# A change to a kernel

A Trainium2 kernel in raw Bass. Each change is traced through the code before it is run; then its result is given, and at the end why.

## The inputs

From the reference program:

~~~python
D_MODEL = 1024
BATCH = 1
SEQ = 256
DEPTH = 1
N_META = 16
LEAD = 128
N_PAD = LEAD - N_META
M_HEADS = 4
M_HEAD_DIM = D_MODEL // M_HEADS
M_INNER = M_HEADS * M_HEAD_DIM
CONV_W = 4
CHUNK = 64
F_BIAS_LO = 3.0
F_BIAS_HI = 6.0
A_HEADS = 8
A_HEAD_DIM = D_MODEL // (2 * A_HEADS)
A_VDIM = 2 * A_HEAD_DIM
A_INNER = A_HEADS * A_VDIM
Q_BLOCK = 128
N_EXPERTS = 16
N_GROUPS = 4
EXPERTS_PER_GROUP = N_EXPERTS // N_GROUPS
TOP_K = 2
D_EXPERT = D_MODEL
DN_ALPHA = (2 * DEPTH) ** 0.25
DN_BETA = (8 * DEPTH) ** -0.25
LN_EPS = 1e-5
NEG = -1e30
SPLITS = (M_INNER, M_INNER, M_HEADS, M_HEADS, A_INNER, A_INNER, A_INNER, D_MODEL, D_MODEL)
D_IN = 7176
kernel_name = 'hybrid_mlstm_diffattn_groupmoe_block'
~~~

The reference program's inputs, by name, type and shape:

~~~text
x: float32 [1, 256, 1024]
meta_tokens: float32 [16, 1024]
ln_in_g: float32 [1024]
ln_in_b: float32 [1024]
w_in: float32 [1, 1024, 7176]
conv_w: float32 [1, 4, 1024]
conv_b: float32 [1, 1024]
wq_m: float32 [1, 4, 256, 256]
wk_m: float32 [1, 4, 256, 256]
wv_m: float32 [1, 4, 256, 256]
b_i: float32 [1, 4]
b_f: float32 [1, 4]
m_norm_g: float32 [1, 1024]
lam_q1: float32 [1, 64]
lam_k1: float32 [1, 64]
lam_q2: float32 [1, 64]
lam_k2: float32 [1, 64]
a_norm_g: float32 [1, 128]
w_branch_m: float32 [1, 1024, 1024]
w_branch_a: float32 [1, 1024, 1024]
w_out: float32 [1, 1024, 1024]
ln1_g: float32 [1, 1024]
ln1_b: float32 [1, 1024]
ln2_g: float32 [1, 1024]
ln2_b: float32 [1, 1024]
w_router: float32 [1024, 16]
router_bias: float32 [16]
w_gate_e: float32 [1, 16, 1024, 1024]
w_up_e: float32 [1, 16, 1024, 1024]
w_down_e: float32 [1, 16, 1024, 1024]
~~~

## The kernel

This version passes the check below. Parts that the changes do not touch are left out, as marked.

~~~python
import math
from contextlib import ExitStack
import concourse.bass as bass
from concourse import mybir
F32 = mybir.dt.float32
F32R = mybir.dt.float32r
I32 = mybir.dt.int32
BF16 = mybir.dt.bfloat16
ALU = mybir.AluOpType
ACT = mybir.ActivationFunctionType
AX = mybir.AxisListType
P = 128
D = 1024
KB = D // P
META = 16
T = 256
S = META + T
TT = T // P
# ... lines 19 to 22 left out
NE, NG, EPG = 16, 4, 4
# ... lines 24 to 31 left out
XM, OG, KA, QA, VA, GA, WM, GB, WA = range(9)
COLUMN = {XM: 0, OG: 1024, QA: 2056, KA: 3080, VA: 4104, GA: 5128, GB: 6152}
MATRICES = [XM, OG, "heads", KA, QA, VA, GA, WM, GB, WA, "out"]
PIECES = 2 * KB
NBUF = 4
OUT_BASE = PIECES * 9
# ... lines 38 to 53 left out
    def settle(self):
        self.eng.wait_ge(self.sem, self.base + self.n)
def build(ctx, nc, x, meta, ln_in_g, ln_in_b, w_in, conv_w, conv_b, wq, wk, wv, b_i, b_f, m_norm_g,
          lam_q1, lam_k1, lam_q2, lam_k2, a_norm_g, w_bm, w_ba, w_out, ln1_g, ln1_b, ln2_g, ln2_b,
# ... lines 58 to 68 left out
    raw = perm("raw", [P, 3, KB, D])
    split_area = top[0]
    whi = perm("whi", [P, NBUF, 4 * P], F32R)
    wlo = perm("wlo", [P, NBUF, 4 * P], F32R)
    ident = perm("ident", [P, P])
# ... lines 74 to 76 left out
    before = perm("before", [P, P])
# ... lines 78 to 113 left out
    hres = at("hres", [P, TT, D], 17408)
    F = 25600
    xt = at("xt", [P, 3, D], F)
    rows_in = at("rows_in", [P, 2, D], F + 12288)
# ... lines 118 to 139 left out
    hh = at("hh", [P, TT, D], F + 55616)
    va = at("va", [P, 3, D], F)
    qa = at("qa", [P, 2, KB, T], F + 12288)
    vat = at("vat", [P, KB, S], F + 28672)
    oall = at("oall", [P, TT, D], F + 28672)
# ... lines 145 to 158 left out
    h1 = at("h1", [P, TT, D], F)
    acc = at("acc", [P, TT, D], F + 8192)
    h1t = at("h1t", [P, KB, T], 0)
    lgt = at("lgt", [NE, T], F + 16384)
    rt = at("rt", [P, 16, TT * NE], F + 17408)
    gsb = at("gsb", [P, D], 9216)
    usb = at("usb", [P, D], 13312)
# ... lines 166 to 181 left out
    gate_x = at("gate_x", [P, KB, D], F + 31264)
    up_x = (at("up_x0", [P, 2, D], split_area + 8192 - work),
            at("up_x1", [P, 2, D], 0))
    zsb = at("zsb", [P, D], 17408)
# ... lines 186 to 189 left out
    rows1 = at("rows1", [P, 2, D], F + 23072)
    ps = nc.alloc_psum_tensor("ps", [P, 8, 512], F32)
# ... lines 192 to 195 left out
    s.x_in2 = nc.alloc_semaphore("x_in2")
    s.crow_in = nc.alloc_semaphore("crow_in")
    s.rows_in_in = nc.alloc_semaphore("rows_in_in")
    s.gb_in = nc.alloc_semaphore("gb_in")
    s.lam_in = nc.alloc_semaphore("lam_in")
    s.wif_in = nc.alloc_semaphore("wif_in")
# ... lines 202 to 208 stand in the diff
    s.consts = nc.alloc_semaphore("consts")
    s.dve = nc.alloc_semaphore("dve")
    s.act = nc.alloc_semaphore("act")
    s.pool = nc.alloc_semaphore("pool")
# ... lines 213 to 218 stand in the diff
    s.ht_t = nc.alloc_semaphore("ht_t")
    s.h_full = nc.alloc_semaphore("h_full")
    s.h_hi = nc.alloc_semaphore("h_hi")
    s.h_lo = nc.alloc_semaphore("h_lo")
    s.wif_split = nc.alloc_semaphore("wif_split")
    s.if_done = nc.alloc_semaphore("if_done")
    s.hi_ready = nc.alloc_semaphore("hi_ready")
    s.lo_ready = nc.alloc_semaphore("lo_ready")
    s.pieces_used = nc.alloc_semaphore("pieces_used")
# ... lines 228 to 274 left out
    s.ym_full = nc.alloc_semaphore("ym_full")
    s.ya_full = nc.alloc_semaphore("ya_full")
    s.merged_s = nc.alloc_semaphore("merged_s")
    s.mg_hi_s = nc.alloc_semaphore("mg_hi_s")
    s.mg_lo_s = nc.alloc_semaphore("mg_lo_s")
    s.resid_done = nc.alloc_semaphore("resid_done")
    s.var1 = nc.alloc_semaphore("var1")
# ... lines 282 to 287 stand in the diff
    s.h1t_dve = nc.alloc_semaphore("h1t_dve")
    s.logit_done = nc.alloc_semaphore("logit_done")
    s.logit_sb = nc.alloc_semaphore("logit_sb")
    s.logit_t = nc.alloc_semaphore("logit_t")
    s.router_exp = nc.alloc_semaphore("router_exp")
    s.exp_r = nc.alloc_semaphore("exp_r")
# ... lines 294 to 339 left out
    def _(sp):
        dram = {WM: w_bm[0], WA: w_ba[0], "out": w_out[0]}
        free = {KA: ("lo", 1), QA: ("lo", 2), VA: ("heads", 0), GA: ("lo", 3), WM: ("lo", 4),
                GB: ("lo", 5), WA: ("lo", 6), "out": ("lo", 7)}
        for j in range(3):
            src = meta if j == 0 else x[0, P * (j - 1):P * j, :]
            sp.dma_start(xt[0:src.shape[0], j, :], src).then_inc((s.x_in0, s.x_in1, s.x_in2)[j], 16)
        sp.wait_ge(s.x_in1, 16)
        for m, what in enumerate(MATRICES):
            if what == OG:
                sp.wait_ge(raw_in[0][0], 16)
                for j, v in enumerate((ln_in_g, ln_in_b)):
                    sp.dma_start(rows_in[:, j, :], v.partition_broadcast(P)).then_inc(s.rows_in_in, 16)
            if what == KA:
                sp.dma_start(wr[:], w_router.rearrange("(k p) e -> p k e", p=P)).then_inc(s.wr_in, 16)
                sp.dma_start(rbias[:], router_bias.partition_broadcast(P)).then_inc(s.rb_in, 16)
            if what == "heads":
                for j, w in enumerate((wq, wk, wv)):
# ... lines 358 to 360 left out
            if what in free:
                kind, done = free[what]
                if kind == "lo":
                    sp.wait_ge(s.lo_ready, PIECES * done)
                else:
                    sp.wait_ge(s.hp_done, 28)
            for q in range(4):
                if what == XM:
# ... lines 369 to 374 left out
                else:
                    src = rows_of(w_in[0, :, COLUMN[what]:COLUMN[what] + D], q)
                sp.dma_start(raw_quarter(m % 3, q), src).then_inc(raw_in[m % 3][q], 16)
        for j, (w, done) in enumerate(((w_gate, 8), (w_up, 9), (w_down, 10))):
            if j == 2:
                sp.wait_ge(s.mg_lo_s, KB)
                for q in range(4):
                    sp.dma_start(gate_x[:, 2 * q:2 * q + 2, :], rows_of(w_gate[0, 1], q)).then_inc(gate_x_in[q], 16)
            sp.wait_ge(s.lo_ready, PIECES * done)
            for q in range(4):
                sp.dma_start(raw_quarter(ESLOT[j], q), rows_of(w[0, 0], q)).then_inc(raw_in[ESLOT[j]][q], 16)
        for q, (read, n) in enumerate(((s.pieces_used, OUT_BASE + PIECES + NBUF), (s.logit_done, 1))):
            sp.wait_ge(read, n)
            sp.dma_start(up_x[q][:], rows_of(w_up[0, 1], q)).then_inc(up_x_in[q], 16)
        sp.wait_ge(s.units_ready, 1)
        def expert_rows(w, e, q):
            return w[0, bass.ds(e, 1), 256 * q:256 * q + 256, :].rearrange("e (j p) c -> p (e j) c", p=P)
        def last_block(e):
            return sp.value_load(blocks[0:1, 2, bass.ds(e, 1)], min_val=0, max_val=UNITS)
        def fetch_gate(e, odd):
            last = last_block(e - 2)
            for q in range(4):
                sp.wait_ge(s.gate_used, last * 4 + (q + 1))
                if odd:
# ... lines 399 to 401 left out
        def fetch_rest(e, odd):
            first = isinstance(e, int) and e == 1
            if not first:
                last = last_block(e - 2)
                for q in range(2):
                    sp.wait_ge(s.up_used, last * 4 + (q + 1))
                    if odd:
# ... lines 409 to 420 left out
        half = NE // 4 - 1
        with sp.Fori(0, half) as i:
# ... lines 423 to 426 left out
        with sp.Fori(half, NE // 2 - 2) as i:
# ... lines 428 to 439 left out
    def _(pool):
        own = Steps(pool, s.pool)
        for t, v in ((ident, 0.0), (late, 0.0), (ahead, 0.0), (before, 1.0), (sel, 0.0), (ones, 1.0),
# ... lines 443 to 456 left out
        own(pool.affine_select(out=ident[:], in_=ident[:], compare_op=ALU.not_equal, fill=1.0, base=0,
                               pattern=[[-1, P]], channel_multiplier=1))
        own(pool.affine_select(out=late[:], in_=late[:], compare_op=ALU.is_gt, fill=BIG, base=1,
                               pattern=[[1, P]], channel_multiplier=-1))
        own(pool.affine_select(out=ahead[:], in_=ahead[:], compare_op=ALU.is_gt, fill=-BIG, base=1,
                               pattern=[[-1, P]], channel_multiplier=1))
        own(pool.affine_select(out=before[:], in_=before[:], compare_op=ALU.is_gt, fill=0.0, base=0,
                               pattern=[[1, P]], channel_multiplier=-1))
        own(pool.affine_select(out=sel[:], in_=sel[:], compare_op=ALU.not_equal, fill=1.0, base=0,
                               pattern=[[-1, MH], [0, P]], channel_multiplier=1))
        own.settle()
        pool.drain().then_inc(s.consts, 1)
        pool.wait_ge(s.var_ready, 3)
# ... lines 470 to 482 stand in the diff
                pool.wait_ge(s.conv_sig, i * 2 + (j + 1))
                pool.tensor_tensor(xc[:, bass.ds(i * 2 + j, 1), :], xc[:, bass.ds(i * 2 + j, 1), :],
                                   csig[:, j:j + 1, :], ALU.mult).then_inc(s.xc_ready, 1)
        pool.wait_ge(s.if_done, 1)
        pool.wait_ge(s.xc_ready, KB + 2)
        pool.memset(vm[:, :, :, MD:MD + 1], 1.0).then_inc(s.vm_ones, 1)
# ... lines 489 to 497 left out
        pool.memset(qa[0:AD, 1, :, :], 0.0).then_inc(s.qa_zero, 1)
        pool.wait_ge(s.qa_zero, 2)
        pool.wait_ge(s.var8, 1)
        pool.tensor_tensor(rstd8[:], ve8[:], minus_half[:, 0:TT * MH], ALU.pow).then_inc(s.rstd8_ready, 1)
        pool.wait_ge(s.vara, 1)
        pool.tensor_tensor(rstda[:], vea[:], minus_half[:], ALU.pow).then_inc(s.rstda_ready, 1)
# ... lines 504 to 516 stand in the diff
        for t in range(TT):
            pool.wait_ge(s.fin_var, t + 1)
            pool.tensor_tensor(rstd[:, t:t + 1], ve[:, t:t + 1], minus_half[:, t:t + 1], ALU.pow).then_inc(s.fin_rstd, 1)
    @block.scalar
    def _(act):
        for r0, v in ((0, conv_w[0].rearrange("w (b c) -> (w b) c", c=P)), (32, conv_b[0].rearrange("(b c) -> b c", c=P)),
                      (40, ln_in_g.rearrange("(b c) -> b c", c=P)), (48, ln_in_b.rearrange("(b c) -> b c", c=P)),
                      (56, m_norm_g[0].rearrange("(b c) -> b c", c=P)), (64, a_norm_g),
                      (65, ln1_g[0].rearrange("(b c) -> b c", c=P)), (73, ln1_b[0].rearrange("(b c) -> b c", c=P))):
# ... lines 526 to 530 left out
        for j, v in enumerate((lam_q1, lam_q2, lam_k1, lam_k2)):
            act.dma_start(lamv[:, j, :], v[0].partition_broadcast(P)).then_inc(s.lam_in, 16)
        for k in range(KB):
            act.wait_ge(s.h_full, k + 1)
            act.copy(hi_h[:, k, :], hfull[:, k % 2, :]).then_inc(s.h_hi, 1)
        def split(section, blk, odd):
            for kh in range(2):
                if section == XM:
# ... lines 539 to 542 left out
                act.wait_ge(s.pieces_used, blk * 2 + (PIECES * section + kh + 1))
                b = 2 * odd + kh
                act.copy(whi[:, b, :].rearrange("p (k c) -> p k c", c=P), piece(section, blk, kh)).then_inc(s.hi_ready, 1)
        def evacuate(section, blk, odd):
            if section in (WM, WA):
                return
            act.wait_ge(s.pieces_used, blk * 2 + (PIECES * section + 2 + NBUF))
            src = ps[:, bank(section, odd), :]
            b1 = bass.ds(blk, 1)
            if section == XM:
                act.copy(xm[:, b1, CONV - 1:], src[:, 0:S].unsqueeze(1)).then_inc(evac[XM], 1)
            elif section == OG:
                act.activation(ot[:, b1, :], src[:, 0:T].unsqueeze(1), ACT.Sigmoid).then_inc(evac[OG], 1)
            elif section == KA:
                act.copy(ka[:, b1, :], src[:, 0:S].unsqueeze(1)).then_inc(evac[KA], 1)
            elif section == QA:
                act.mul(qa[0:AD, 0, b1, :], src[0:AD, 0:T].unsqueeze(1), AD ** -0.5)
                act.mul(qa[AD:P, 1, b1, :], src[AD:P, 0:T].unsqueeze(1), AD ** -0.5).then_inc(evac[QA], 1)
            elif section == VA:
                act.copy(vat[:, b1, :], src[:, 0:S].unsqueeze(1)).then_inc(evac[VA], 1)
            else:
                act.activation(sg[:, b1, :], src[:, 0:T].unsqueeze(1), ACT.Sigmoid).then_inc(evac[section], 1)
        def stream(section, following, extra=None):
            if section in (XM, OG, GA, GB, WA):
                for blk in range(KB - 2):
                    split(section, blk + 1, (blk + 1) % 2)
                    evacuate(section, blk, blk % 2)
                    if extra:
                        extra(blk, blk % 2)
            else:
                with act.Fori(0, KB // 2 - 1) as i:
                    for j in range(2):
                        split(section, i * 2 + (j + 1), (j + 1) % 2)
                        evacuate(section, i * 2 + j, j)
                        if extra:
                            extra(i * 2 + j, j)
            split(section, KB - 1, 1)
            evacuate(section, KB - 2, 0)
            if extra:
                extra(KB - 2, 0)
            if following == "out":
                split_out(0)
                split_out(1)
            elif following is not None:
                split(following, 0, 0)
            evacuate(section, KB - 1, 1)
            if extra:
                extra(KB - 1, 1)
        def split_out(n):
            if n % 4 == 0:
                act.wait_ge(raw_in[slot_of("out")][n // 4], 16 * lap_of("out"))
            act.wait_ge(s.pieces_used, OUT_BASE + n + 1)
            act.copy(whi[:, n % NBUF, :], out_piece(n)).then_inc(s.hi_ready, 1)
        def conv_sigmoid(behind, odd):
# ... lines 597 to 601 left out
            act.activation(csig[:, odd, :], xc[:, bass.ds(blk, 1), :], ACT.Sigmoid).then_inc(s.conv_sig, 1)
        split(XM, 0, 0)
        act.wait_ge(s.wif_in, 16)
        act.wait_ge(s.consts, 1)
        for narrow, wide in ((ident_b, ident), (late_b, late), (ahead_b, ahead)):
            act.copy(narrow[:], wide[:]).then_inc(s.masks_ready, 1)
        act.copy(wif_hi[:, :, 0:MH], wif[:, :, MH:2 * MH]).then_inc(s.wif_split, 1)
        act.copy(wif_hi[:, :, 32:32 + MH], wif[:, :, 0:MH]).then_inc(s.wif_split, 1)
# ... lines 610 to 616 stand in the diff
        for g in range(16):
            act.wait_ge(s.hp_done, g + 1)
            if g % 2 == 0:
                act.copy(qm[:, g // 2, :], ps[:, 4 + g % 4, 0:T]).then_inc(s.hp_act, 1)
            else:
                act.mul(km[:, g // 2, :], ps[:, 4 + g % 4, 0:S], MD ** -0.5).then_inc(s.hp_act, 1)
# ... lines 623 to 628 left out
        for g in range(16, 28):
# ... lines 630 to 632 left out
            act.copy(vm[0:n, st, h, 0:MD], ps[0:n, 4 + g % 4, 0:MD]).then_inc(s.hp_act, 1)
# ... lines 634 to 645 left out
        stream(KA, QA)
        act.wait_ge(s.qa_zero, 2)
        stream(QA, VA)
        stream(VA, None)
        for g in range(6):
            st, half = divmod(g, 2)
            n = STILES[st][1]
            act.wait_ge(s.va_t, g + 1)
            act.copy(va[0:n, st, 512 * half:512 * half + 512], ps[0:n, 4 + g % 4, :]).then_inc(s.va_ready, 1)
        def softmax_exp(h):
# ... lines 656 to 659 left out
            for t, (c0, n) in ((1, (144, S)), (0, (0, 144))):
                for half in range(2):
                    last = act.activation(ea[:, h % 2, half, c0:c0 + n], ps[:, 4 + 2 * (h % 2) + half, c0:c0 + n],
                                          ACT.Exp, bias=nmax[:, h % 2, t, half:half + 1],
                                          accum_out=rsum[:, h % 2, t, half:half + 1])
# ... lines 665 to 673 left out
        for h in range(AH):
# ... lines 675 to 681 left out
            act.copy(att[:], ps[:, 0, 0:3 * P]).then_inc(s.at_act, 1)
        split(GA, 0, 0)
        squares(AH - 1)
        def branch_hi(full, hi_sem, hi):
            def step(blk, odd):
                act.wait_ge(full, blk + 1)
                act.copy(hi[:, bass.ds(blk, 1), :], mtmp[:, odd:odd + 1, :]).then_inc(hi_sem, 1)
            return step
        stream(GA, WM, branch_hi(s.ym_full, s.ym_hi_s, ym_hi))
        stream(WM, GB)
        act.wait_ge(evac[WM], KB + 2)
        stream(GB, WA, branch_hi(s.ya_full, s.ya_hi_s, ya_hi))
        def merged_hi(ahead, odd):
            blk = ahead - 1
            if blk >= 0:
                act.wait_ge(s.merged_s, blk + 3)
                act.copy(mg_hi[:, blk, :], merged[:, blk, :]).then_inc(s.mg_hi_s, 1)
# ... lines 699 to 708 stand in the diff
            act.activation(h1t[:, k, :], turned1[:, k, :], ACT.Identity, bias=chan[:, C_L1B + k:C_L1B + k + 1],
                           scale=chan[:, C_L1G + k:C_L1G + k + 1]).then_inc(s.h1t_act, 1)
        act.activation(table_load[:], neglam[0:1, :], ACT.Exp)
        act.wait_ge(s.logit_done, 1)
        act.copy(lgt[:], ps[0:NE, 4, 0:T]).then_inc(s.logit_sb, 1)
        act.wait_ge(s.router_exp, 1)
# ... lines 715 to 722 stand in the diff
        act.wait_ge(s.units_ready, 1)
        count = act.value_load(total[:], min_val=NE, max_val=UNITS - 2)
        with act.Fori(0, count) as u:
            for half in range(2):
                act.wait_ge(s.gate_used, u * 4 + 4)
                act.copy(gsb[:, 512 * half:512 * half + 512], ps[:, half, :]).then_inc(s.gsb_ready, 1)
            for half in range(2):
                act.wait_ge(s.up_used, u * 4 + 4)
                act.copy(usb[:, 512 * half:512 * half + 512], ps[:, 2 + half, :]).then_inc(s.usb_ready, 1)
            act.wait_ge(s.gate_ready, u + 1)
            act.activation(gsig[:], gate[:], ACT.Sigmoid).then_inc(s.gsig_ready, 1)
            for half in range(2):
                act.wait_ge(s.down_used, u * 4 + 4)
                act.copy(zsb[:, 512 * half:512 * half + 512], ps[:, 6 + half, :]).then_inc(s.z_ready, 1)
    @block.vector
    def _(dve):
        own = Steps(dve, s.dve)
        for j, n in enumerate((META, P, P)):
            dve.wait_ge((s.x_in0, s.x_in1, s.x_in2)[j], 16)
            for c in range(2):
                own(dve.bn_stats(stats[0:n, j, c, :], xt[0:n, j, 512 * c:512 * c + 512]))
        own.settle()
        for j, n in enumerate((META, P, P)):
            own(dve.bn_aggr(mv[0:n, j, :], stats[0:n, j, :, :]))
        own.settle()
        for j, n in enumerate((META, P, P)):
            dve.tensor_scalar(ve[0:n, j:j + 1], mv[0:n, j, 1:2], EPS, None, ALU.add).then_inc(s.var_ready, 1)
        dve.wait_ge(s.rstd_ready, 2)
        for j, n in enumerate((META, P, P)):
            dve.tensor_scalar(xt[0:n, j, :], xt[0:n, j, :], mv[0:n, j, 0:1], rstd[0:n, j:j + 1],
                              ALU.subtract, ALU.mult).then_inc(s.xn_ready, 1)
# ... lines 754 to 761 left out
        for k in range(KB):
# ... lines 763 to 765 left out
            dve.tensor_scalar(hfull[:, k % 2, :], ps[:, k % 4, 0:S], chan[:, C_LNG + k:C_LNG + k + 1],
                              chan[:, C_LNB + k:C_LNB + k + 1], ALU.mult, ALU.add).then_inc(s.h_full, 1)
# ... lines 768 to 770 left out
        def split(section, blk, odd):
            for kh in range(2):
                b = 2 * odd + kh
                dve.wait_ge(s.hi_ready, blk * 2 + (PIECES * section + kh + 1))
# ... lines 775 to 777 left out
        def evacuate(section, blk, odd):
            if section not in (WM, WA):
                return
            dve.wait_ge(s.pieces_used, blk * 2 + (PIECES * section + 2 + NBUF))
            src = ps[:, bank(section, odd), 0:T].unsqueeze(1)
            b1 = bass.ds(blk, 1)
            if section == WM:
                dve.tensor_tensor(merged[:, b1, :], src, sg[:, b1, :], ALU.mult).then_inc(evac[WM], 1)
            else:
                dve.wait_ge(s.merged_s, blk + 1)
                dve.tensor_tensor(mtmp[:, odd:odd + 1, :], src, sg[:, b1, :], ALU.mult).then_inc(evac[WA], 1)
                dve.wait_ge(evac[WA], blk + 3)
                dve.tensor_tensor(merged[:, b1, :], mtmp[:, odd:odd + 1, :], merged[:, b1, :],
# ... lines 791 to 797 stand in the diff
                    extra(blk, blk % 2)
            else:
                with dve.Fori(0, KB // 2 - 1) as i:
                    own.base = i * (2 * per)
                    for j in range(2):
                        if ahead_of:
                            ahead_of(i * 2 + j, j)
                        split(section, i * 2 + (j + 1), (j + 1) % 2)
                        evacuate(section, i * 2 + j, j)
                        if extra:
                            extra(i * 2 + j, j)
                assert own.n == n0 + 2 * per
                own.base = 0
                own.n = n0 + (KB - 2) * per
            if ahead_of:
                ahead_of(KB - 2, 0)
            split(section, KB - 1, 1)
            evacuate(section, KB - 2, 0)
            if extra:
                extra(KB - 2, 0)
            if ahead_of:
                ahead_of(KB - 1, 1)
            if following == "out":
                split_out(0)
                split_out(1)
            elif following is not None:
                split(following, 0, 0)
            evacuate(section, KB - 1, 1)
            if extra:
                extra(KB - 1, 1)
        def split_out(n):
            dve.wait_ge(s.hi_ready, OUT_BASE + n + 1)
            dve.tensor_tensor(wlo[:, n % NBUF, :], out_piece(n), whi[:, n % NBUF, :].bitcast(F32),
                              ALU.subtract).then_inc(s.lo_ready, 1)
        def conv(last_blk, odd):
            if not odd:
                return
            pair = [last_blk - 1 if isinstance(last_blk, int) else dve.snap(last_blk - 1), last_blk]
            for blk in pair:
                own(dve.tensor_scalar(xc[:, bass.ds(blk, 1), :], xm[:, bass.ds(blk, 1), 0:S], c_conv(0, blk),
                                      chan[:, bass.ds(blk + C_CONVB, 1)], ALU.mult, ALU.add))
            for w in range(1, CONV):
                for b, blk in enumerate(pair):
                    dve.wait_ge(s.dve, own.base + own.n - 1 + (w == CONV - 1 and b == 1))
                    ins = dve.scalar_tensor_tensor(out=xc[:, bass.ds(blk, 1), :], in0=xm[:, bass.ds(blk, 1), w:w + S],
                                                   scalar=c_conv(w, blk), in1=xc[:, bass.ds(blk, 1), :],
                                                   op0=ALU.mult, op1=ALU.add)
# ... lines 845 to 848 left out
        split(XM, 0, 0)
        dve.wait_ge(s.wif_split, 2)
        for a, b in ((0, MH), (32, 0)):
            own(dve.tensor_tensor(wif_lo[:, :, a:a + MH], wif[:, :, b:b + MH],
                                  wif_hi[:, :, a:a + MH].bitcast(F32), ALU.subtract))
        own.settle()
        dve.sem_inc(s.wif_split, 1)
        dve.wait_ge(s.lam_in, 64)
# ... lines 857 to 863 stand in the diff
        own(dve.tensor_tensor(neglam[:], lams[:, 3:4], lams[:, 2:3], ALU.subtract))
        own.settle()
        own(dve.tensor_scalar(neglam[:], neglam[:], -LAM_INIT, None, ALU.add))
        dve.wait_ge(s.gb_in, 32)
        dve.wait_ge(s.if_done, 1)
        own(dve.memset(scan[:, :, 0:SCAN], 0.0))
        own(dve.tensor_scalar(gtmp[:, 0, :], ps[0:MH, 0, 0:S], gate_bias[:, 1:2], None, ALU.add))
# ... lines 871 to 887 left out
        b_at = prefix(0, 1, ALU.add)
        own(dve.scalar_tensor_tensor(out=gtmp[:, 0, :], in0=scan[:, 2, SCAN:], scalar=gate_bias[:, 0:1],
                                     in1=scan[:, b_at, SCAN:], op0=ALU.add, op1=ALU.subtract))
# ... lines 891 to 901 left out
        for g in range(4):
            t, half = divmod(g, 2)
            dve.wait_ge(s.ot_t, g + 1)
            dve.tensor_copy(hh[:, t, 512 * half:512 * half + 512], ps[:, g, :]).then_inc(s.ot_ready, 1)
# ... lines 906 to 945 left out
        def head_stats(blk, odd):
            own(dve.bn_stats(stats8[:, bass.ds(blk, 1), :].rearrange("p a b -> p (a b)"),
                             hh8[:, bass.ds(blk, 1), :].rearrange("p a b -> p (a b)")))
        def head_norm(blk, odd):
# ... lines 950 to 952 left out
        stream(KA, QA, head_stats, per=1)
# ... lines 954 to 957 left out
        dve.tensor_scalar(ve8[:], mv8[:, :, 1], EPS, None, ALU.add).then_inc(s.var8, 1)
        dve.wait_ge(s.rstd8_ready, 1)
        stream(QA, VA, head_norm)
        stream(VA, None)
        def row_max(h):
            dve.wait_ge(s.s_done, h + 1)
            b = 4 + 2 * (h % 2)
            for t, (c0, n) in enumerate(((0, 144), (144, S))):
                last = dve.tensor_reduce(nmax[:, h % 2, t, :], ps[:, b:b + 2, c0:c0 + n], AX.X, ALU.max, negate=True)
            last.then_inc(s.nmax_done, 1)
        def combine(h):
            e = h % 2
            for t, (c0, n) in ((1, (144, S)), (0, (0, 144))):
# ... lines 971 to 976 left out
                ins = dve.scalar_tensor_tensor(out=ea[:, e, 0, c0:c0 + n], in0=ea[:, e, 1, c0:c0 + n],
                                               scalar=rinv[:, e, t, 1:2], in1=ea[:, e, 0, c0:c0 + n],
                                               op0=ALU.mult, op1=ALU.add)
# ... lines 980 to 999 left out
        def output_norm(blk, odd):
            two = bass.ds(blk * 2, 2)
            dve.wait_ge(s.rstda_ready, 1)
            dve.tensor_tensor(o4[:, two, :], o4[:, two, :], rstda[:, two].unsqueeze(2).to_broadcast([P, 2, AV]),
                              ALU.mult).then_inc(s.ya_ready, 1)
        def branch(full, hi_sem, lo_sem, hi, lo, gain):
            def scale(blk, odd):
                dve.wait_ge(lo_sem, blk + 1)
                dve.tensor_scalar(mtmp[:, odd:odd + 1, :], turned[:, bass.ds(blk, 1), :], gain(blk), None,
                                  ALU.mult).then_inc(full, 1)
            def low(blk, odd):
                dve.wait_ge(hi_sem, blk + 1)
                b1 = bass.ds(blk, 1)
                dve.tensor_tensor(lo[:, b1, :], mtmp[:, odd:odd + 1, :], hi[:, b1, :].bitcast(F32),
# ... lines 1014 to 1021 left out
        dve.tensor_scalar(vea[:], ssq[:], 1.0 / AV, EPS, ALU.mult, ALU.add).then_inc(s.vara, 1)
        dve.wait_ge(s.o_copied, AH)
        def norm_and_low(blk, odd):
            output_norm(blk, odd)
            low(blk, odd)
        stream(GA, WM, norm_and_low, ahead_of=scale)
        stream(WM, GB)
        dve.wait_ge(s.ya_t, 1)
        scale, low = branch(s.ya_full, s.ya_hi_s, s.ya_lo_s, ya_hi, ya_lo, lambda blk: chan[:, C_AG:C_AG + 1])
        stream(GB, WA, low, ahead_of=scale)
        def merged_lo(ahead, odd):
            blk = ahead - 1
            if blk >= 0:
                dve.wait_ge(s.mg_hi_s, blk + 1)
                dve.tensor_tensor(mg_lo[:, blk, :], merged[:, blk, :], mg_hi[:, blk, :].bitcast(F32),
                                  ALU.subtract).then_inc(s.mg_lo_s, 1)
        dve.wait_ge(s.ya_lo_s, KB + 2)
        dve.sem_inc(s.merged_s, 2)
        stream(WA, "out", merged_lo)
        merged_lo(KB, 0)
        for n in range(2, PIECES):
            split_out(n)
        def variance(t, buf, summed, ready):
            for c in range(2):
                dve.wait_ge(*summed(c))
                own(dve.bn_stats(stats[:, t, c, :], buf[:, t, 512 * c:512 * c + 512]))
            own.settle()
            own(dve.bn_aggr(mv[:, t, :], stats[:, t, :, :]))
# ... lines 1050 to 1056 stand in the diff
                                         in0=hres[:, t, 512 * c:512 * c + 512], scalar=ALPHA,
                                         in1=ps[:, 4 + 2 * t + c, :], op0=ALU.mult,
                                         op1=ALU.add).then_inc(s.resid_done, 1)
            variance(t, h1, lambda c: (s.resid_done, 2 * t + c + 1), s.var1)
        for t in range(TT):
            dve.wait_ge(s.rstd1, t + 1)
            dve.tensor_scalar(h1[:, t, :], h1[:, t, :], mv[:, t, 0:1], rstd[:, t:t + 1],
                              ALU.subtract, ALU.mult).then_inc(s.xn1_ready, 1)
        for k in range(4):
            dve.wait_ge(s.h1_t, 1 if k < 2 else 3)
            dve.tensor_scalar(h1t[:, k, :], turned1[:, k, :], chan[:, C_L1G + k:C_L1G + k + 1],
                              chan[:, C_L1B + k:C_L1B + k + 1], ALU.mult, ALU.add).then_inc(s.h1t_dve, 1)
# ... lines 1069 to 1072 left out
        def first_max(src, r_eq, r_key, r_one, out_row, groups):
            n = NG if groups else NE
            rank = rank16[:, NE - n:NE].unsqueeze(1).to_broadcast([P, TT, n])
            own(dve.tensor_reduce(r_one, src, AX.X, ALU.max))
            own.settle()
            own(dve.tensor_tensor(r_eq, src, r_one.unsqueeze(2).to_broadcast([P, TT, n]), ALU.is_equal))
# ... lines 1079 to 1083 left out
            own(dve.tensor_tensor(out_row, r_key, r_one.unsqueeze(2).to_broadcast([P, TT, n]), ALU.is_equal))
# ... lines 1085 to 1088 left out
        def pick_tokens(e, b):
            for t in range(TT):
                dve.tensor_scalar(pick[:, t, :], slotno[:].rearrange("p a b -> p (a b)"), boff[:, bass.ds(b, 1)],
                                  slot[:, t, bass.ds(e, 1)], ALU.add, ALU.is_equal).then_inc(s.pick_ready, 1)
# ... lines 1093 to 1106 left out
        own(dve.tensor_tensor(val(2), val(1), rt[:, 15, 8:8 + TT].unsqueeze(2).to_broadcast([P, TT, NE]), ALU.mult))
        own.settle()
        dve.wait_ge(s.rb_in, 16)
        own(dve.tensor_tensor(val(3), val(2), rbias[:].unsqueeze(1).to_broadcast([P, TT, NE]), ALU.add))
# ... lines 1111 to 1117 left out
        own(dve.tensor_scalar(g8, g8, BIG, -BIG, ALU.mult, ALU.add))
        own.settle()
        own(dve.tensor_tensor(grp(3), grp(3), rt[:, 4, 0:TT * NG].rearrange("p (t g) -> p t g", g=NG).unsqueeze(3)
                              .to_broadcast([P, TT, NG, EPG]), ALU.add))
        own.settle()
        first_max(val(3), val(5), val(6), rt[:, 15, 16:16 + TT], val(7), False)
        own(dve.scalar_tensor_tensor(out=val(3), in0=val(7), scalar=-3.0 * BIG, in1=val(3), op0=ALU.mult, op1=ALU.add))
        own.settle()
        first_max(val(3), val(5), val(6), rt[:, 15, 20:20 + TT], val(8), False)
        dve.tensor_tensor(mask[:], val(7), val(8), ALU.add).then_inc(s.mask_ready, 1)
# ... lines 1128 to 1130 left out
        own(dve.tensor_reduce(rt[:, 15, 24:24 + TT], val(9), AX.X, ALU.add))
# ... lines 1132 to 1135 left out
        own(dve.scalar_tensor_tensor(out=slot[:], in0=ps[:, 6, 0:TT * NE].rearrange("p (t e) -> p t e", e=NE),
                                     scalar=1.0, in1=mask[:], op0=ALU.add, op1=ALU.mult))
        own(dve.tensor_copy(counts[:], ps[0:1, 6, 2 * NE:3 * NE]))
        own.settle()
        own(dve.tensor_scalar(slot[:], slot[:], -1.0, None, ALU.add))
        own.settle()
        pick_tokens(0, 0)
        own(dve.tensor_tensor(comb[:], val(9), rt[:, 15, 28:28 + TT].unsqueeze(2).to_broadcast([P, TT, NE]), ALU.mult))
        own(dve.tensor_scalar(nblk_f[:], counts[:], float(SLOTS), 1.0, ALU.is_gt, ALU.add))
        own.settle()
        for c in (2, 3):
            own(dve.scalar_tensor_tensor(out=nblk_f[:], in0=counts[:], scalar=float(c * SLOTS), in1=nblk_f[:],
                                         op0=ALU.is_gt, op1=ALU.add))
# ... lines 1149 to 1152 left out
        for step in (1, 2, 4, 8):
            own(dve.tensor_tensor(ends_f[:, 1 - src, 32:], ends_f[:, src, 32:], ends_f[:, src, 32 - step:32 - step + NE],
                                  ALU.add))
# ... lines 1156 to 1159 left out
        own(dve.tensor_scalar(blocks[:, 2, :], ends_f[:, src, 32:], -1.0, None, ALU.add))
# ... lines 1161 to 1167 left out
        every = unitno[:].unsqueeze(2).to_broadcast([1, UNITS, NE])
        own(dve.tensor_tensor(passed[:], every, ends_f[:, src, 32:].unsqueeze(1).to_broadcast([1, UNITS, NE]), ALU.is_ge))
        own.settle()
        own(dve.tensor_reduce(unit_f[:, 0, :], passed[:], AX.X, ALU.add))
        own.settle()
        own(dve.tensor_tensor(passed[:], passed[:], nblk_f[:].unsqueeze(1).to_broadcast([1, UNITS, NE]), ALU.mult))
        own.settle()
        own(dve.tensor_reduce(unit_f[:, 1, :], passed[:], AX.X, ALU.add))
# ... lines 1176 to 1186 left out
        with dve.Fori(0, count) as u:
            dve.wait_ge(s.tg_done, u + 1)
            dve.tensor_reduce(gate[:], ps[:, 4:6, :].rearrange("p a (k h s) -> p (a k) s h", h=2, s=SLOTS), AX.X,
                              ALU.add).then_inc(s.gate_ready, 1)
# ... lines 1191 to 1194 left out
            dve.tensor_reduce(upv[:], ps[:, 6:8, :].rearrange("p a (k h s) -> p (a k) s h", h=2, s=SLOTS), AX.X,
                              ALU.add).then_inc(s.moe_dve, 1)
            dve.wait_ge(s.moe_dve, u * 2 + 2)
            dve.tensor_tensor(hid[:], gate[:], upv[:], ALU.mult).then_inc(s.hid_ready, 1)
            for j in range(4):
# ... lines 1200 to 1202 left out
                dve.tensor_tensor(acc[:, t, cols], ps[:, 2 + j, :], acc[:, t, cols], ALU.add).then_inc(s.acc_added, 1)
# ... lines 1204 to 1213 left out
        for t in range(TT):
            for c in range(2):
                cols = slice(512 * c, 512 * c + 512)
                dve.wait_ge(s.scat_done, count * 4 + (2 * t + c + 1))
                dve.tensor_tensor(acc[:, t, cols], ps[:, 2 + 2 * t + c, :], acc[:, t, cols],
                                  ALU.add).then_inc(s.acc_added, 1)
            variance(t, acc, lambda c: (s.acc_added, count * 4 + (2 * t + c + 5)), s.fin_var)
        dve.wait_ge(s.rows2_in, 32)
        for t in range(TT):
            own(dve.scalar_tensor_tensor(out=acc[:, t, :], in0=acc[:, t, :], scalar=mv[:, t, 0:1],
                                         in1=rows1[:, 0, :], op0=ALU.subtract, op1=ALU.mult))
            dve.wait_ge(s.fin_rstd, t + 1)
            own.settle()
            dve.scalar_tensor_tensor(out=acc[:, t, :], in0=acc[:, t, :], scalar=rstd[:, t:t + 1],
                                     in1=rows1[:, 1, :], op0=ALU.mult, op1=ALU.add).then_inc(s.fin_ready, 1)
    @block.tensor
    def _(pe):
        mm = pe.matmul
        pe.sem_inc(s.pieces_used, NBUF)
        def keep_warm(bank_no, n):
            for _ in range(n):
                mm(ps[:, bank_no, 0:P], ident[:], ident[:], start=True, stop=True)
        pe.wait_ge(s.consts, 1)
        pe.wait_ge(s.crow_in, 128)
        pe.transpose(ps[:, 7, 0:81], crow[:], ident[0:81, 0:81]).then_inc(s.rows_t, 1)
        pe.wait_ge(s.xn_ready, 3)
        for k in range(KB):
# ... lines 1241 to 1243 left out
            pe.transpose(ps[:, k % 4, 0:META], xt[0:META, 0, c], ident[0:META, 0:META])
            pe.transpose(ps[:, k % 4, META:META + P], xt[:, 1, c], ident[:])
            pe.transpose(ps[:, k % 4, META + P:S], xt[:, 2, c], ident[:]).then_inc(s.ht_t, 1)
        keep_warm(7, 16)
        pe.wait_ge(s.h_lo, KB)
        def stream(section, hi, lo, c0, before_sem):
            n = S - c0 if section in (XM, OG, KA, QA, VA, GA, GB) else T
            if before_sem is not None:
                pe.wait_ge(*before_sem)
            pe.sem_inc(evac[section], 2)
            with pe.Fori(0, KB // 2) as i:
                for j in range(2):
                    o = ps[:, bank(section, j), 0:n]
                    pe.wait_ge(evac[section], i * 2 + (j + 1))
                    for kh in range(2):
                        b = 2 * j + kh
                        pe.wait_ge(s.lo_ready, i * 4 + (PIECES * section + 2 * j + kh + 1))
                        for kk in range(4):
                            k = 4 * kh + kk
                            w1, w2 = whi[:, b, P * kk:P * kk + P], wlo[:, b, P * kk:P * kk + P]
                            mm(o, w1, hi[:, k, c0:c0 + n], start=(k == 0), stop=False)
                            mm(o, w1, lo[:, k, c0:c0 + n], start=False, stop=False)
                            last = mm(o, w2, hi[:, k, c0:c0 + n], start=False, stop=(k == KB - 1))
                        last.then_inc(s.pieces_used, 1)
        stream(XM, hi_h, lo_h, 0, None)
        stream(OG, hi_h, lo_h, META, None)
        pe.wait_ge(s.wif_split, 3)
        pe.wait_ge(evac[XM], KB + 2)
        o = ps[0:64, 0, 0:S]
        for k in range(KB):
            for n, (w, m) in enumerate(((wif_hi, hi_h), (wif_hi, lo_h), (wif_lo, hi_h))):
# ... lines 1275 to 1296 left out
        for st, (s0, n) in enumerate(STILES):
            pe.transpose(ps[0:n, 7, MH * st:MH * st + MH], gtmp[:, 0, s0:s0 + n], ident[0:MH, 0:MH])
        for t in range(TT):
            last = pe.transpose(ps[:, 7, 12 + MH * t:12 + MH * t + MH], gtmp[:, 1, META + P * t:META + P * t + P],
                                ident[0:MH, 0:MH])
        last.then_inc(s.gates_t, 1)
        pe.wait_ge(evac[OG], KB + 2)
        for g in range(4):
            t, half = divmod(g, 2)
            for k in range(4):
                last = pe.transpose(ps[:, g, P * k:P * k + P], ot[:, 4 * half + k, P * t:P * t + P], ident[:])
            last.then_inc(s.ot_t, 1)
        def scores(h):
# ... lines 1310 to 1316 left out
            for st, (c0, t0, rows, m0, mn) in enumerate(((0, 0, P, META, 112), (256, 112, P, 0, P),
# ... lines 1318 to 1326 left out
            for st, (c0, t0, rows) in enumerate(((0, 0, P), (256, 112, P), (400, 240, META))):
# ... lines 1328 to 1349 left out
        stream(KA, hi_h, lo_h, 0, (s.hh_done, TT * (MH - 1)))
        pe.wait_ge(s.hh_done, TT * MH)
        stream(QA, hi_h, lo_h, META, None)
        stream(VA, hi_h, lo_h, 0, (evac[KA], KB + 2))
        pe.wait_ge(evac[QA], KB + 2)
        pe.wait_ge(evac[VA], KB + 2)
        for g in range(6):
            st, half = divmod(g, 2)
# ... lines 1358 to 1360 left out
            for k in range(4):
                last = pe.transpose(ps[0:n, 4 + g % 4, P * k:P * k + P], vat[:, 4 * half + k, s0:s0 + n], ident[:])
            last.then_inc(s.va_t, 1)
        def attend(h):
# ... lines 1365 to 1368 left out
            for half in range(2):
                b = 4 + 2 * (h % 2) + half
                for t, (c0, n) in enumerate(((0, 144), (144, S))):
                    mm(ps[:, b, c0:c0 + n], qa[:, half, h, P * t:P * t + P], ka[:, h, 0:n], start=True, stop=False,
# ... lines 1373 to 1376 left out
        def turn(src, turned):
            for k in range(KB):
                for t in range(TT):
                    c = T * (k % 2) + P * t
                    last = pe.transpose(ps[:, 4 + k // 2, c:c + P], src[:, t, P * k:P * k + P], ident[:])
# ... lines 1382 to 1384 left out
        for h in range(AH):
# ... lines 1386 to 1390 left out
            pe.transpose(ps[:, 0, 0:P], ea[:, e, 0, 0:P], ident[:])
            pe.transpose(ps[:, 0, P:2 * P], ea[:, e, 0, 144:144 + P], ident[:])
            pe.transpose(ps[:, 0, 2 * P:3 * P], ea[:, e, 0, 144 + P:144 + 2 * P], ident[:])
            pe.transpose(ps[0:META, 1, 0:P], ea[:, e, 0, P:P + META], ident[:])
            pe.transpose(ps[0:META, 1, P:2 * P], ea[:, e, 0, 144 + 2 * P:144 + S], ident[:]).then_inc(s.tr_done, 1)
# ... lines 1396 to 1413 left out
        stream(GA, hi_h, lo_h, META, (s.o_copied, AH))
# ... lines 1415 to 1418 left out
        stream(WM, ym_hi, ym_lo, 0, (evac[GA], KB + 2))
        stream(GB, hi_h, lo_h, META, None)
        pe.wait_ge(s.ya_lo_s, KB + 2)
        stream(WA, ya_hi, ya_lo, 0, (evac[WM], KB + 2))
        for n in range(PIECES):
            k, half = divmod(n, 2)
            pe.wait_ge(s.mg_lo_s, k + 1)
            pe.wait_ge(s.lo_ready, OUT_BASE + n + 1)
            for t in range(TT):
                o = ps[:, 4 + 2 * t + half, :]
                c = slice(P * t, P * t + P)
                mm(o, mg_hi[:, k, c], whi[:, n % NBUF, :], start=(k == 0), stop=False)
                mm(o, mg_lo[:, k, c], whi[:, n % NBUF, :], start=False, stop=False)
                last = mm(o, mg_hi[:, k, c], wlo[:, n % NBUF, :], start=False, stop=(k == KB - 1))
            last.then_inc(s.pieces_used, 1)
        pe.wait_ge(evac[GB], KB + 2)
        pe.wait_ge(evac[WA], KB + 2)
        keep_warm(0, 26)
        for t in range(TT):
            pe.wait_ge(s.xn1_ready, t + 1)
            for k in (0, 1, 4, 5, 2, 3, 6, 7):
                last = pe.transpose(turned1[:, k, P * t:P * t + P], h1[:, t, P * k:P * k + P], ident[:])
                if t == TT - 1 and k % 2:
                    last.then_inc(s.h1_t, 1)
        pe.wait_ge(s.wr_in, 16)
        pe.wait_ge(s.resid_done, 2 * TT)
        for n, k in enumerate((0, 4, 1, 5, 2, 6, 3, 7)):
# ... lines 1446 to 1455 stand in the diff
        mm(ps[:, 6, 0:NE], before[:], mask[:, 0, :], start=True, stop=True, **g)
        mm(ps[:, 6, NE:2 * NE], ones[:], mask[:, 0, :], start=True, stop=False, **g)
        mm(ps[:, 6, NE:2 * NE], before[:], mask[:, 1, :], start=False, stop=True, **g)
        mm(ps[:, 6, 2 * NE:3 * NE], ones[:], mask[:, 0, :], start=True, stop=False, **g)
        mm(ps[:, 6, 2 * NE:3 * NE], ones[:], mask[:, 1, :], start=False, stop=True, **g).then_inc(s.rank_done, 1)
        pe.sem_inc(s.acc_added, 4)
# ... lines 1462 to 1465 left out
                   stop=True).then_inc(s.scat_done, 1)
        def gather():
            for k in range(KB):
                for t in range(TT):
                    last = mm(ps[:, k // 4, P * (k % 4):P * (k % 4) + P], h1[:, t, P * k:P * k + P],
                              pick[:, t, :], start=(t == 0), stop=(t == 1))
# ... lines 1472 to 1478 stand in the diff
            def product(j, lhs, bank0, used):
                for q in range(4):
                    w = raw[:, ESLOT[j], 2 * q:2 * q + 2, :]
                    if j == 0 and odd:
                        w = gate_x[:, 2 * q:2 * q + 2, :]
                        pe.wait_ge(gate_x_in[q], e * 8 + 8)
                    elif j == 1 and q < 2 and odd:
# ... lines 1486 to 1504 left out
            for k in range(KB):
                last = pe.transpose(ps[:, 4 + k // 4, P * (k % 4):P * (k % 4) + P], gsb[:, P * k:P * k + P], ident[:])
# ... lines 1507 to 1509 left out
            for k in range(KB):
                last = pe.transpose(ps[:, 6 + k // 4, P * (k % 4):P * (k % 4) + P], usb[:, P * k:P * k + P], ident[:])
# ... lines 1512 to 1515 left out
            for t in range(TT):
                last = pe.transpose(ps[:, 0, P * t:P * t + P], wpick[:, t, :], ident[:])
# ... lines 1518 to 1523 left out
        with pe.Fori(0, NE // 2) as i:
            for odd in range(2):
                e = pe.snap(i * 2 + odd)
                blocks_of_e = pe.value_load(blocks[0:1, 0, bass.ds(e, 1)], min_val=1, max_val=MAXBLK)
                first = pe.value_load(blocks[0:1, 1, bass.ds(e, 1)], min_val=0, max_val=UNITS)
                with pe.Fori(0, blocks_of_e) as b:
                    unit(pe.snap(first + b), e, odd)
# ... lines 1531 to 1535 left out
_INS = ['x', 'meta_tokens', 'ln_in_g', 'ln_in_b', 'w_in', 'conv_w', 'conv_b', 'wq_m', 'wk_m', 'wv_m', 'b_i', 'b_f',
        'm_norm_g', 'lam_q1', 'lam_k1', 'lam_q2', 'lam_k2', 'a_norm_g', 'w_branch_m', 'w_branch_a', 'w_out',
        'ln1_g', 'ln1_b', 'ln2_g', 'ln2_b', 'w_router', 'router_bias', 'w_gate_e', 'w_up_e', 'w_down_e']
_OUTS = [((1, T, D), 'float32')]
def kernel(**inputs):
# ... lines 1541 to 1549 left out
    for i, (shape, dtype) in enumerate(_OUTS):
# ... lines 1551 to 1556 left out
~~~

## The check

Each version is built for the chip and then run in the instruction-level simulator with its race detector on. The run must end, and the outputs must be finite and agree with the reference within bounds. A version can fail by a data race, a semaphore race, a deadlock, NaN or inf, wrong values, a read of memory that it has not written, or a refusal by the build. The simulator fills memory that was never written with NaN and refuses most reads of bytes that still belong to an earlier tile.

## Change 1, to the kernel above

~~~diff
--- before.py
+++ after.py
@@ -202,7 +202,6 @@
     s.wr_in = nc.alloc_semaphore("wr_in")
     s.rb_in = nc.alloc_semaphore("rb_in")
     s.heads_in = nc.alloc_semaphore("heads_in")
-    s.rows1_in = nc.alloc_semaphore("rows1_in")
     s.rows2_in = nc.alloc_semaphore("rows2_in")
     s.stored = nc.alloc_semaphore("stored")
     s.masks_ready = nc.alloc_semaphore("masks_ready")
@@ -213,6 +212,7 @@
     s.xn_ready = nc.alloc_semaphore("xn_ready")
     s.var_ready = nc.alloc_semaphore("var_ready")
     s.rstd_ready = nc.alloc_semaphore("rstd_ready")
+    s.hres_scaled = nc.alloc_semaphore("hres_scaled")
     s.hres_ready = nc.alloc_semaphore("hres_ready")
     s.rows_t = nc.alloc_semaphore("rows_t")
     s.chan_ready = nc.alloc_semaphore("chan_ready")
@@ -282,6 +282,7 @@
     s.rstd1 = nc.alloc_semaphore("rstd1")
     s.xn1_ready = nc.alloc_semaphore("xn1_ready")
     s.h1_ready = nc.alloc_semaphore("h1_ready")
+    s.h1_back = nc.alloc_semaphore("h1_back")
     s.acc_ready = nc.alloc_semaphore("acc_ready")
     s.h1_t = nc.alloc_semaphore("h1_t")
     s.h1t_act = nc.alloc_semaphore("h1t_act")
@@ -470,13 +471,6 @@
         pool.tensor_tensor(rstd[0:META, 0:1], ve[0:META, 0:1], minus_half[0:META, 0:1],
                            ALU.pow).then_inc(s.rstd_ready, 1)
         pool.tensor_tensor(rstd[:, 1:3], ve[:, 1:3], minus_half[:, 1:3], ALU.pow).then_inc(s.rstd_ready, 1)
-        pool.wait_ge(s.xn_ready, 3)
-        pool.wait_ge(s.rows_in_in, 32)
-        own(pool.tensor_tensor(hres[:], xt[:, 1:3, :], rows_in[:, 0, :].unsqueeze(1).to_broadcast([P, TT, D]),
-                               ALU.mult))
-        own.settle()
-        pool.tensor_tensor(hres[:], hres[:], rows_in[:, 1, :].unsqueeze(1).to_broadcast([P, TT, D]),
-                           ALU.add).then_inc(s.hres_ready, 1)
         pool.sem_inc(s.xc_ready, 2)
         with pool.Fori(0, KB // 2) as i:
             for j in range(2):
@@ -504,13 +498,6 @@
         for t in range(TT):
             pool.wait_ge(s.var1, t + 1)
             pool.tensor_tensor(rstd[:, t:t + 1], ve[:, t:t + 1], minus_half[:, t:t + 1], ALU.pow).then_inc(s.rstd1, 1)
-        pool.wait_ge(s.h1_t, 4)
-        pool.wait_ge(s.xn1_ready, TT)
-        pool.wait_ge(s.rows1_in, 32)
-        own(pool.tensor_tensor(h1[:], h1[:], rows1[:, 0, :].unsqueeze(1).to_broadcast([P, TT, D]), ALU.mult))
-        own.settle()
-        pool.tensor_tensor(h1[:], h1[:], rows1[:, 1, :].unsqueeze(1).to_broadcast([P, TT, D]),
-                           ALU.add).then_inc(s.h1_ready, 1)
         pool.wait_ge(s.resid_done, 2 * TT)
         pool.memset(zsb[:], 0.0).then_inc(s.z_ready, 2)
         pool.memset(wpt[:], 0.0).then_inc(s.wpt_ready, 1)
@@ -610,7 +597,7 @@
         stream(XM, OG)
         act.wait_ge(s.lam_sum, 1)
         act.activation(lams[:, 2:4], lams[:, 0:2], ACT.Exp).then_inc(s.lam_exp, 1)
-        act.wait_ge(s.hres_ready, 1)
+        act.wait_ge(s.hres_ready, TT)
         stream(OG, None, conv_sigmoid)
         for odd in range(2):
             conv_sigmoid(KB + odd, odd)
@@ -699,10 +686,6 @@
         stream(WA, "out", merged_hi)
         merged_hi(KB, 0)
         for n in range(2, PIECES):
-            if n == NBUF:
-                act.wait_ge(s.mg_lo_s, KB)
-                for j, v in enumerate((ln1_g, ln1_b)):
-                    act.dma_start(rows1[:, j, :], v[0].partition_broadcast(P)).then_inc(s.rows1_in, 16)
             split_out(n)
         for k in range(4, KB):
             act.wait_ge(s.h1_t, 2 if k < 6 else 4)
@@ -715,8 +698,12 @@
         for t in range(TT):
             act.activation(rt[:, 1, NE * t:NE * t + NE], rt[:, 0, NE * t:NE * t + NE], ACT.Exp,
                            bias=rt[:, 15, t:t + 1], accum_out=rt[:, 15, 4 + t:5 + t]).then_inc(s.exp_r, 1)
-        act.wait_ge(s.h1_ready, 1)
         for t in range(TT):
+            for half in range(2):
+                act.wait_ge(s.h1_back, 2 * t + half + 1)
+                act.copy(h1[:, t, 512 * half:512 * half + 512], ps[:, 2 * t + half, :]).then_inc(s.h1_ready, 1)
+        for t in range(TT):
+            act.wait_ge(s.h1_ready, 2 * t + 2)
             act.mul(acc[:, t, :], h1[:, t, :], ALPHA).then_inc(s.acc_ready, 1)
         for j, v in enumerate((ln2_g, ln2_b)):
             act.dma_start(rows1[:, j, :], v[0].partition_broadcast(P)).then_inc(s.rows2_in, 16)
@@ -791,7 +778,7 @@
                                   ALU.add).then_inc(s.merged_s, 1)
         def stream(section, following, extra=None, per=0, ahead_of=None):
             n0 = own.n
-            if section == WA:
+            if section in (XM, WA):
                 for blk in range(KB - 2):
                     split(section, blk + 1, (blk + 1) % 2)
                     evacuate(section, blk, blk % 2)
@@ -857,7 +844,19 @@
         own(dve.tensor_tensor(lamp[:], lamv[:, 0:2, :], lamv[:, 2:4, :], ALU.mult))
         own.settle()
         dve.tensor_reduce(lams[:, 0:2], lamp[:], AX.X, ALU.add).then_inc(s.lam_sum, 1)
-        stream(XM, OG)
+        def residual(blk, odd):
+            n = blk - 2
+            if n not in range(2 * TT):
+                return
+            t, add = n % TT, n // TT
+            dve.wait_ge(s.rows_in_in, 32)
+            if add:
+                dve.wait_ge(s.hres_scaled, t + 1)
+                dve.tensor_tensor(hres[:, t, :], hres[:, t, :], rows_in[:, 1, :], ALU.add).then_inc(s.hres_ready, 1)
+            else:
+                dve.wait_ge(s.xn_ready, t + 2)
+                dve.tensor_tensor(hres[:, t, :], xt[:, t + 1, :], rows_in[:, 0, :], ALU.mult).then_inc(s.hres_scaled, 1)
+        stream(XM, OG, residual)
         dve.wait_ge(evac[XM], KB + 2)
         stream(OG, None, conv, per=CONV - 1)
         dve.wait_ge(s.lam_exp, 1)
@@ -1050,7 +1049,7 @@
             own.settle()
             dve.tensor_scalar(ve[:, t:t + 1], mv[:, t, 1:2], EPS, None, ALU.add).then_inc(ready, 1)
         dve.wait_ge(s.pieces_used, OUT_BASE + PIECES + NBUF)
-        dve.wait_ge(s.hres_ready, 1)
+        dve.wait_ge(s.hres_ready, TT)
         for t in range(TT):
             for c in range(2):
                 dve.scalar_tensor_tensor(out=h1[:, t, 512 * c:512 * c + 512],
@@ -1446,10 +1445,18 @@
             pe.wait_ge(s.h1t_dve if k < 4 else s.h1t_act, k % 4 + 1)
             last = mm(ps[0:NE, 4, 0:T], wr[:, k, :], h1t[:, k, :], start=(n == 0), stop=(n == KB - 1))
         last.then_inc(s.logit_done, 1)
+        def turn_back(t):
+            for half in range(2):
+                for k in range(4):
+                    last = pe.transpose(ps[:, 2 * t + half, P * k:P * k + P], h1t[:, 4 * half + k, P * t:P * t + P],
+                                        ident[:])
+                last.then_inc(s.h1_back, 1)
+        turn_back(0)
         pe.wait_ge(s.logit_sb, 1)
         for t in range(TT):
             last = pe.transpose(ps[:, 5, NE * t:NE * t + NE], lgt[:, P * t:P * t + P], ident[0:NE, 0:NE])
         last.then_inc(s.logit_t, 1)
+        turn_back(1)
         keep_warm(7, 26)
         pe.wait_ge(s.mask_ready, 1)
         g = dict(skip_group_check=True)
@@ -1472,7 +1479,7 @@
             last.then_inc(s.gath_done, 1)
         keep_warm(7, 6)
         pe.wait_ge(s.pick_ready, TT)
-        pe.wait_ge(s.h1_ready, 1)
+        pe.wait_ge(s.h1_ready, 2 * TT)
         gather()
         pe.wait_ge(s.units_ready, 1)
         def unit(u, e, odd):
~~~

### Trace

1. Hunks in order.
- `rows1_in` is removed; `hres_scaled` and `h1_back` are allocated.
- Pool loses the two `hres` operations with their waits on `xn_ready` and `rows_in_in`.
- Pool loses the two `h1` operations with their waits on `h1_t`, `xn1_ready` and `rows1_in`.
- ACT: `hres_ready` is awaited at TT = 2. The ln1 DMAs into `rows1` are gone. Four copies from `ps` banks 0 to 3 into `h1` raise `h1_ready` to 4, before `acc` is formed.
- DVE: XM joins the unrolled stream. A new extra, `residual`, does the multiply and add on `hres`. The later wait becomes `hres_ready` ≥ TT.
- PE: `turn_back(0)` and `turn_back(1)` transpose `h1t` into banks 0 to 3. The gather waits for `h1_ready` ≥ 4.

2. Do the unrolled trips of `residual` cover everything? `blk` runs 0 to 5, so n = -2 to 3. Trips 0 and 1 return. blk 2: n=0, t=0, multiply, `xn_ready` ≥ 2. blk 3: t=1, `xn_ready` ≥ 3. blk 4: n=2, t=0, add, `hres_scaled` ≥ 1. blk 5: t=1, `hres_scaled` ≥ 2. The tail calls give n = 4 and 5, which return. `xt[:, t+1]` has its final value at `xn_ready` = t+2, since j=0 increments first. `hres_ready` reaches 2. Each add follows its multiply by a semaphore, which is what the Trainium skill's VectorE page asks for on a read after a write on the same engine.

3. Can the new waits in XM stall in a cycle? DVE at blk 2 needs `rows_in_in` ≥ 32. SP issues those two DMAs on reaching OG, after the four XM quarters and `sp.wait_ge(raw_in[0][0], 16)`, none of which depends on DVE's blk 2. ACT waits for `hres_ready` ≥ 2 only after `stream(XM, OG)`, whose splits include piece 0 of OG. DVE needs ACT's XM splits 0 to 6 by blk 5, and ACT issues those before its wait. No cycle appears. `per` is 0 for XM and `residual` does not call `own`, so the DVE step count stays consistent.

4. Operands: the `hres` multiply is SBUF with SBUF, [P, D] fp32, legal on DVE. Is `rows_in` or `xt` overwritten earlier than before? The ACT gate before OG still covers both adds, since it needs `hres_ready` = 2, and the adds come after the multiplies that read `xt`. Pool's loop of `xc` waits for `conv_sig`, which is raised in the OG stream, so dropping Pool's waits there exposes nothing visible.

5. Late part, PSUM. `turn_back(t)` writes banks 2t and 2t+1. The line defining `turned1` is left out; if it lies in banks 0 to 3, are its readers done? PE's logit loop waits, over k, for `h1t_dve` up to 4 and `h1t_act` up to 4, so all eight reads of `turned1` have completed before the last logit matmul. The logits are in bank 4, `logit_t` in bank 5, rank in bank 6, and the `keep_warm` calls after `turn_back(1)` in bank 7. The gather writes banks 0 and 1 after `h1_ready` ≥ 4, that is after all four ACT copies. Banks are clean.

6. Overwriting `h1`: the earlier transposes out of `h1` finished before `h1_t`, hence before `h1t`, the logits and `h1_back`. DVE's normalisation precedes `xn1_ready`. The ACT copies therefore follow every old reader. Values: `h1t` is scale times xn plus bias per channel, so transposing block 4*half+k into columns P*k of bank 2t+half gives the scaled, biased `h1`, the same as the removed Pool pair.

7. ACT order: it waits for `logit_done`, copies `lgt`, waits for `router_exp`, then waits for `h1_back`. PE does `turn_back(0)` without waiting for ACT, then `logit_sb`, `logit_t` and `turn_back(1)`. No cycle. `acc` is formed after `h1_ready` ≥ 2t+2. The ln2 DMAs into `rows1` occupy F+23072 to F+31264, ending exactly where `gate_x` begins. The removed ln1 rows leave no printed waiter.

8. The new reader of `h1t` needs its lifetime checked. `h1t = at("h1t", [P, KB, T], 0)` covers 8*256*4 = 8192 bytes, offsets 0 to 8192. What else lives there? `up_x` has `at("up_x1", [P, 2, D], 0)`, 2*1024*4 = 8192 bytes at the same offset 0. The two overlap completely.

9. Who writes `up_x1`, and when? On SP the pair `(s.logit_done, 1)` gives `sp.wait_ge(s.logit_done, 1)` and then `sp.dma_start(up_x[1][:], rows_of(w_up[0, 1], 1))`. Before the change the last reader of `h1t` was the logit matmul that raises `logit_done`, so that wait was exactly enough. Now `last.then_inc(s.logit_done, 1)` is followed by `turn_back(0)`, eight transposes reading `h1t[:, 0:8, 0:128]`, and, after `logit_sb`, by `turn_back(1)`, reading columns 128 to 256.

10. Could another SP wait hold the DMA back? The last SP waits before it are on `mg_lo_s` ≥ 8, `lo_ready` up to 16*10, and `pieces_used` ≥ `OUT_BASE + PIECES + NBUF`. All are met by the end of the output projection, before `logit_done`. None concerns `h1_back` or `h1_ready`. The diff leaves the SP block alone, so nothing orders the DMA write against the sixteen new transposes. `turn_back(1)` is the more exposed, since it stands behind an ACT copy and two router transposes while the DMA may already be landing weights.

11. The consequence in values would be up-projection weights appearing in `h1`, but that depends on timing. The missing order itself holds on every schedule.

12. Weighing: the `hres` move to DVE closes with its waits, the PSUM banks close with `h1t_*` and `h1_ready`, and no deadlock shows. The remaining fault is the SP load of `up_x1` over `h1t`, released by `logit_done` while PE still reads `h1t`. The race detector should report this unordered write and read before any comparison of outputs. The forecast is a data race.

Verdict before the run: it fails with a data race (chance of passing: 4 in 100).

### Result

The version failed with a data race.

~~~text
RaceCondition: Single-core race (core 0)
WRITE(up_x1_158) without proper synchronization with prior op READ(h1t_135) which is PE instruction #2285, but this WRITE is only synchronized with PE instructions through #2284. The current op is SDMA packets on HWDGE queue of SP (qSPDynamicHW) engines 0,1,2,3,4,5,6,7,8,9,10,11,12,13,14,15 (#67 on engine 0).
Prior Instruction I-5283 :  PE Matmult out=[dt.float32@ps_set:[[4096, 128], [1, 128]]] in=[dt.float32@ident_52_set:[[128, 128], [1, 128]], dt.float32@h1t_135_set:[[2048, 128], [1, 128]]] start_tensor_calc=True stop_tensor_calc=True is_transpose=True tile_size=(128, 128) tile_position=(0, 0) 
Current Instruction I-251 :  SP DMACopy wait:S[logit_done]>=1 out=[dt.float32@up_x1_158_set:[[2048, 128], [1024, 2], [1, 1024]]] in=[dt.float32@in_w_up_e_dram_set+1310720:[[1024, 128], [131072, 2], [1, 1024]]] queue=qSPDynamicHW mode=Copy oob_is_err=True cce_op=AluOpType.bypass single_packet=False ant_dge_precooked=True  update:S[up_x_in_1]+=16
~~~

## Trying a fix

Steps 8 to 10 found it: the SP write to `up_x1` waits only for `logit_done`, PE #2284, while #2285 is the first `turn_back(0)` transpose of `h1t`. The repair must cover all sixteen; `h1_back` at `2 * TT` = 4 is raised by the last.

~~~diff
--- before.py
+++ after.py
@@ -385,5 +385,5 @@
             for q in range(4):
                 sp.dma_start(raw_quarter(ESLOT[j], q), rows_of(w[0, 0], q)).then_inc(raw_in[ESLOT[j]][q], 16)
-        for q, (read, n) in enumerate(((s.pieces_used, OUT_BASE + PIECES + NBUF), (s.logit_done, 1))):
+        for q, (read, n) in enumerate(((s.pieces_used, OUT_BASE + PIECES + NBUF), (s.h1_back, 2 * TT))):
             sp.wait_ge(read, n)
             sp.dma_start(up_x[q][:], rows_of(w_up[0, 1], q)).then_inc(up_x_in[q], 16)
~~~

The two calls of `turn_back` raise `h1_back` four times, so 4 comes after every read of `h1t`, the logit matmuls included. `turn_back(1)` needs only `logit_sb` from ACT, which needs nothing that SP issues after this wait, so no cycle appears. No allocation changes. The remaining risk is a second fault behind the first, perhaps in the new copies into `h1` or a left-out reader; the printed waits argue against one. Chance of passing: 90 in 100.

The patched version passed the check.

The pass confirms that waiting for `h1_back` at `2 * TT` orders the load of `up_x1` after the new reads, and that no second fault or deadlock lay behind it in the simulator; the patched version was not run on a chip. The patch cures the fault and keeps the whole change. It gives up the overlap of that load with the sixteen transposes, which the shared bytes forbid. No other printed line needs mending.

## Why change 1 failed

The deciding rule is that a write over bytes in use must be ordered after every earlier read of them. That it applies here rests on the code's offsets and the message. Before the change the logit matmuls were the last readers of `h1t`, so `logit_done` protected them. One count covers all the reads, since matmuls complete in program order, as the Trainium skill's page on TensorE says. A chip is exposed too: DMA and PE run independently. The failing version was not run on a chip, so no corrupted values were observed there.

The trace in hindsight. The forecast was right. Steps 8 to 10 decided it, and they hold: the overlap at offset 0, the release by `logit_done`, and the absence of any other SP wait that would cover the added reads.

The message names only the first unordered read, in `turn_back(0)`. Step 10's remark on `turn_back(1)` is about timing and agrees with it, since both groups are unordered against the load. Step 5 rested on the left-out definition of `turned1`, and said so.

The patched version keeps the moved `hres` work, the ACT copies and PSUM banks 0 to 3, so its run settles the doubts of steps 2 to 7 for the simulator only.

To carry over. When a change adds a late reader to a buffer placed at a fixed offset, look up every other tensor that overlaps its bytes and check that whatever releases a later writer is ordered after all the reads, the new one included, even where the writer's engine is not in the diff.
